# A change to a kernel

A Trainium2 kernel in Tile. Each change is traced through the code before it is run; then its result is given, and at the end why.

## The inputs

From the reference program:

~~~python
D_MODEL = 1024
BATCH = 1
SEQ = 256
DEPTH = 2
CHUNK = 64
Q_BLOCK = 128
P_DIM = 256
MLA_HEADS = 8
MLA_NOPE = 64
MLA_ROPE = 32
MLA_V = 64
Q_LORA = 256
KV_LORA = 256
ROPE_BASE = 10000.0
SB_HEADS = 8
SB_DIM = 64
FOX_HEADS = 16
FOX_DIM = 64
D_FF = ((-(-8 * D_MODEL // 3)) + 255) // 256 * 256
DEEPNORM_ALPHA = (2.0 * DEPTH) ** 0.25
DEEPNORM_BETA = (8.0 * DEPTH) ** -0.25
N_EVEN = (DEPTH + 1) // 2
N_ODD = DEPTH // 2
IN_A = Q_LORA + KV_LORA + MLA_ROPE
IN_B = 3 * SB_HEADS * SB_DIM
IN_C = 3 * FOX_HEADS * FOX_DIM + FOX_HEADS
MIX_A = MLA_HEADS * MLA_V + SB_HEADS * SB_DIM
MIX_C = FOX_HEADS * FOX_DIM
DEPTH_2 = 1
D_MIX = D_MODEL
RET_HEADS = 4
RET_DK = 128
RET_DV = 128
RET_CHUNK = 128
NSA_HEADS = 8
NSA_KV_GROUPS = 2
NSA_HPG = NSA_HEADS // NSA_KV_GROUPS
NSA_DH = 64
CMP_LEN = 32
CMP_STRIDE = 16
CMP_HID = 256
SEL_BLOCK = 64
SEL_TOPN = 16
WINDOW = 512
FORCED_SCORE = 1e9
ROPE_THETA = 10000.0
PEER_HEADS = 8
PEER_NKEYS = 128
PEER_TOPK = 16
PEER_DQ = 256
def setup_inputs(seed=0):
    out = dict(first_inputs(seed))
    for name, value in second_inputs(seed + 1).items():
        if name != "x":
            out[name + "_2"] = value
    return out
def setup_inputs(seed=0):
    import zlib
    import numpy as np
    out = dict(_drawn_inputs(seed))
    spreads = {}
    factors = {'a_q_norm': 8.0,
     'a_kv_norm': 8.0,
     'ple_b_gate': 8.0,
     'b_ada_2': 3.448,
     'g_norm_mix_2': 8.0,
     'pe_cmp_k_2': 8.0,
     'pe_cmp_v_2': 8.0,
     'w_cmp_k1_2': 3.569,
     'b_cmp_k1_2': 8.0,
     'w_cmp_k2_2': 3.546,
     'b_cmp_v1_2': 40.966,
     'g_norm_ffn_2': 7.647,
     'g_norm_final_2': 7.789}
    for name, (base, spread) in spreads.items():
        noise = np.random.default_rng([zlib.crc32(name.encode()), seed]).standard_normal(out[name].shape)
        drawn = base * np.exp(spread * noise) if base else spread * noise
        out[name] = __import__('jax').numpy.asarray(drawn.astype(out[name].dtype))
    for name, factor in factors.items():
        out[name] = (out[name] * factor).astype(out[name].dtype)
    return out
~~~

## The kernel

This version passes the check below. Parts that the changes do not touch are left out, as marked.

~~~python
import math
from contextlib import ExitStack
import numpy as np
import concourse.bass as bass
import concourse.tile as tile
from concourse import mybir
F32 = mybir.dt.float32
F32R = mybir.dt.float32r
BF = mybir.dt.bfloat16
U32 = mybir.dt.uint32
AF = mybir.ActivationFunctionType
ALU = mybir.AluOpType
# ... lines 13 to 18 left out
D = 1024
# ... lines 20 to 33 left out
ROWS = ["ln1g0", "ln1b0", "ln2g0", "ln2b0", "pleb0", "ln1g1", "ln1b1", "ln2g1", "ln2b1", "pleb1",
# ... lines 35 to 118 left out
def prep(z):
# ... lines 120 to 151 left out
    for l in range(2):
# ... lines 153 to 155 left out
        ch = np.zeros((2, 6, 128, 2048), np.float32)
# ... lines 157 to 168 left out
    sp = np.split(w, np.cumsum([512, 512, 512, 512, 512, 128, 128, 128, 128, 128, 128]), axis=1)
# ... lines 170 to 183 left out
    dn = z["peer_down_2"][0].reshape(64, 2, 128, 8, 128).transpose(0, 4, 1, 3, 2)
# ... lines 185 to 193 left out
        for nm in ("ln1", "ln2"):
# ... lines 195 to 205 left out
    rows = np.zeros((len(ROWS), D), np.float32)
    for l in range(2):
        for nm in ("ln1", "ln2"):
# ... lines 209 to 221 left out
def build(tc, nc, I, out, dbg=None):
    P = 128
    es = ExitStack()
    cp = es.enter_context(tc.tile_pool(name="cp", bufs=1))
    wp = es.enter_context(tc.tile_pool(name="wp", bufs=1))
    xp = es.enter_context(tc.tile_pool(name="xp", bufs=2))
    sp = es.enter_context(tc.tile_pool(name="sp", bufs=4))
    ps = es.enter_context(tc.tile_pool(name="ps", bufs=4, space=PSUM))
    dr = es.enter_context(tc.tile_pool(name="dr", bufs=1, space=DRAM))
    cnt = [0]
    def nm(s):
        cnt[0] += 1
        return f"{s}_{cnt[0]}"
# ... lines 235 to 242 left out
    def C(k, rows=P):
# ... lines 244 to 254 left out
    modT = cp.tile([P, 4, 8], F32, name="modT")
    def raw(src, n):
        r = wp.tile([P, 2048], F32, tag="wr", name=nm("wr"), bufs=4)
        nc.sync.dma_start(r[:, :n], src)
        return r
    def load(src, n, part, lo_eng=None, before=None, behind=None):
# ... lines 261 to 267 left out
        parts = []
        for o in range(0, n, part):
            hi = wp.tile([P, 1024], F32R, tag="wh", name=nm("wh"), bufs=4)
            lo = wp.tile([P, 1024], F32R, tag="wl", name=nm("wl"), bufs=4)
            eng = dve if lo_eng is None else lo_eng[(o // part) % len(lo_eng)]
            i = act.copy(hi[:, :part], r[:, o:o + part])
            j = eng.tensor_sub(lo[:, :part], r[:, o:o + part], hi[:, :part].bitcast(F32))
            if behind:
                first = behind.pop(0) if isinstance(behind, list) else behind
# ... lines 277 to 297 left out
    def after(inst, prev):
        if prev is not None:
            tc.add_manual_dep(inst.ins, prev.ins.name,
                              mybir.DependencyInfo(mybir.DependencyClass.NoSync, mybir.DependencyReason.DATA),
                              reason="order")
    def mm(o, l, r, start, stop):
        pe.matmul(o, l, r, start=start, stop=stop)
# ... lines 305 to 307 left out
        mm(o, lh, rh, start=first, stop=False)
        mm(o, lh, rl, start=False, stop=False)
        mm(o, ll, rh, start=False, stop=last)
# ... lines 311 to 314 left out
        if dbg is not None and key in dbg:
# ... lines 316 to 331 left out
    def token_major(T, srcs, widths_kc, n, cb, K=8, hook=None, tail=0, before=None, lo_eng=None, behind=None,
                    between=None):
        banks = [acc(), acc()]
        last = []
        k = 0
        for src, kc in zip(srcs, widths_kc):
            for h, l in load(src, kc * n, 2 * n, lo_eng, None if k else before, behind):
                for kk in range(2):
# ... lines 340 to 344 left out
                    else:
                        for tt in range(2):
                            mm3(banks[tt][:, :n], *T(k, tt), h[:, s], l[:, s], k == 0, k == K - 1)
                    k += 1
        for tt in range(2):
            if tt and between:
                between()
            for k, h, l in last:
                mm3(banks[tt][:, :n], *T(k, tt), h, l, k == 0, k == K - 1)
            cb(tt, banks[tt])
    def group8(T, name, n, cb, hook=None, before=None, **how):
        token_major(TX(T), [I[name][0], I[name][1]], [4, 4], n, cb, hook=hook, before=before, **how)
    def feat_pair(T, src=None, bank=None, w=None, by_k=False, between=None):
        b = (bank or acc)()
        w = w or load(src, 2048, 1024)
        for a, k in [(a, k) for k in range(8) for a in range(2)] if by_k else [(a, k) for a in range(2) for k in range(8)]:
            if between and (a, k) == (1, 0):
                between()
# ... lines 363 to 367 left out
    def rstd_of(var, eps, scale, shape, prev=None):
        r = sp.tile(shape, F32, tag="rstd", name=nm("rstd"))
        after(act.activation(r, var, AF.Sqrt, bias=eps, scale=scale), prev)
        dve.reciprocal(r, r)
        return r
    def transposed(src, g=None, b=None, between=None):
        T = T_tiles(range(4))
        ms = [mt().rearrange("p (k t) -> p k t", k=2) for _ in range(4)]
        for tt in range(2):
            if tt and between:
                between()
            for j in range(4):
                for kk in range(2):
                    tr(ms[j][:, kk, tsl(tt)], src[:, tt, tsl(2 * j + kk)])
        if g is None:
            for j in range(4):
                T["last"] = put_hl(*T[j], ms[j])
            return T
        for j0 in (0, 2):
            ts = []
            for j in (j0, j0 + 1):
                t = sp.tile([P, 2, 256], F32, tag="tT", name=nm("tT"), bufs=2)
                for kk in range(2):
                    gc, bc = g[:, 2 * j + kk:2 * j + kk + 1], b[:, 2 * j + kk:2 * j + kk + 1]
                    if j % 2:
                        act.activation(t[:, kk], ms[j][:, kk], AF.Identity, scale=gc, bias=bc)
                    else:
                        dve.tensor_scalar(t[:, kk], ms[j][:, kk], gc, bc, op0=ALU.mult, op1=ALU.add)
                        if j == 0:
                            put_hl(T[j][0][:, kk], T[j][1][:, kk], t[:, kk])
                ts.append(t)
            for j, t in zip((j0, j0 + 1), ts):
                if j:
                    T["last"] = put_hl(*T[j], t)
        return T
    def halves_T(src, g=None, b=None):
        T = T_tiles(range(4))
        ms = []
        def half(tt):
            if not ms:
                ms.extend(mt().rearrange("p (k t) -> p k t", k=2) for _ in range(4))
            for j in range(4):
                for kk in range(2):
                    tr(ms[j][:, kk, tsl(tt)], src[:, tt, tsl(2 * j + kk)])
            for j in range(4):
# ... lines 413 to 419 stand in the diff
                            act.activation(t[:, kk], ms[j][:, kk, tsl(tt)], AF.Identity, scale=gc, bias=bc)
                        else:
                            dve.tensor_scalar(t[:, kk], ms[j][:, kk, tsl(tt)], gc, bc, op0=ALU.mult, op1=ALU.add)
                T["last", tt] = T["last"] = put_hl(h, l, t)
        return T, half
    normed = [None] * 3
    def norm_rows(key):
        return row(key[:3] + "g" + key[3]), row(key[:3] + "b" + key[3])
    def layer_norm(r, grow, brow, between=None):
        parts = (slice(0, 384), slice(384, 768))
        rest = slice(768, D)
        for tt in range(2):
            st = sp.tile([P, 2, 6], F32, tag="st", name=nm("st"), bufs=2)
            mv = sp.tile([P, 3], F32, tag="mv", name=nm("mv"))
# ... lines 434 to 438 left out
            i = act.activation(r[:, tt, rest], r[:, tt, rest], AF.Identity, scale=rs, bias=mv[:, 2:3])
            pool_.tensor_mul(r[:, tt, rest], r[:, tt, rest], grow[:, rest])
            pool_.tensor_add(r[:, tt, rest], r[:, tt, rest], brow[:, rest])
            for s in parts:
                dve.scalar_tensor_tensor(r[:, tt, s], r[:, tt, s], mv[:, 0:1], grow[:, s], op0=ALU.subtract, op1=ALU.mult)
            for s in parts:
# ... lines 445 to 448 left out
        return transposed(r, between=between) if between else None
    def halves(T, name, cb, hook=None, behind=None, between=None):
        for half in range(2):
            token_major(TX(T), [I[name][2 * half], I[name][2 * half + 1]], [4, 4], 512,
                        lambda tt, b, half=half: cb(tt, half, b), hook=None if half else hook,
                        tail=TAIL if half or between else 0, behind=None if half else behind,
                        between=None if half else between)
    def new_x():
        return xp.tile([P, 2, D], F32, tag="x", name=nm("x"))
    def residual(x, r):
# ... lines 459 to 470 stand in the diff
    def PT_tile():
        return Z["ap"].tile([P, 384], F32, tag="PT", name=nm("PT"), bufs=4)
    def transposeP(pt):
        outs = []
        for j in range(2):
            m = mt()
            for b in range(3):
                tr(m[:, tsl(b)], pt[:, j, tsl(b)])
            t = PT_tile()
            if j == 0:
                act.copy(t, m[:, :384])
            else:
# ... lines 483 to 490 stand in the diff
            mx = sp.tile([P, 2], F32, tag="mx", name=nm("mx"))
            dve.reduce_max(mx[:, 0:1], banks[j][:, 0:128], axis=AX.X)
            dve.reduce_max(mx[:, 1:2], banks[j][:, 128:384], axis=AX.X)
            dve.tensor_scalar(mx, mx, -scale, None, op0=ALU.mult)
            for c, s in ((0, slice(0, 128)), (1, slice(128, 384))):
                act.activation(pt[:, j, s], banks[j][:, s], AF.Exp, bias=mx[:, c:c + 1], scale=scale,
                                     accum_out=sm[:, c, j:j + 1])
        dve.reciprocal(sm, sm)
        if gate is not None:
            dve.tensor_mul(sm, sm, gate)
        for j in range(2):
            dve.tensor_scalar(pt[:, j, :128], pt[:, j, :128], sm[:, 0, j:j + 1], None, op0=ALU.mult)
            dve.tensor_scalar(pt[:, j, 128:], pt[:, j, 128:], sm[:, 1, j:j + 1], None, op0=ALU.mult)
        return pt
    def pv(o, PT, v, start=True, stop=True):
        for j in range(2):
            r = o[j * 64:(j + 1) * 64]
            mm(r[:, 0:256], v(0, j), PT[j][:, 0:256], start=start, stop=False)
            mm(r[:, 128:256], v(1, j), PT[j][:, 256:384], start=False, stop=stop)
# ... lines 510 to 512 left out
    def act_set(i, prev=None):
        prev = prev or act.last
        inst = act.add_instruction(mybir.InstLoadActFuncSet(
            name=nc.get_next_instruction_name(), act_func_set_id=i, engine=mybir.EngineType.Activation, ins=[], outs=[]))
        after(inst, prev)
        return inst
    def bmask(pool, k):
        m = pool.tile([P, P], BF, name=nm("mask"))
# ... lines 521 to 523 left out
    def ada_adds(prev):
        while ada["adds"]:
            after(dve.tensor_add(*ada["adds"].pop(0)), prev)
    def ada_chunk(i):
        g, k2 = divmod(i, 4)
        r = raw(I["ada"][i], 2048)
# ... lines 530 to 532 left out
        for kk in range(2):
            k = 2 * k2 + kk
            w = r[:, kk * D:(kk + 1) * D]
            if k == 0:
                after(dve.tensor_scalar(a, w, sc[:, 0:1], None, op0=ALU.mult), ada["gate"])
            else:
                after(dve.scalar_tensor_tensor(a, w, sc[:, k:k + 1], a, op0=ALU.mult, op1=ALU.add), ada["gate"])
        if k2 == 3:
            if g in (0, 3):
                ada_sum(g, a)
            else:
                ada["late"].append((g, a))
    def ada_sum(g, a):
        br = row("bga1" if g == 2 else "bga2") if g in (2, 5) else None
        for hh in range(2):
            m = acc()
            if br is not None:
                mm(m, C("ones"), a[:, csl(hh)], start=True, stop=True)
                ada["adds"].append((ga[:, g // 3, csl(hh)], m, br[:, csl(hh)]))
            else:
                for q in range(4):
                    mm(m[:, q:q + 1], a[:, tsl(hh * 4 + q)], C("ones")[:, 0:1], start=True, stop=True)
                bo = VEC["bada"][0] + g * 8 + hh * 4
                dve.tensor_add(modT[:, {0: 0, 1: 1, 3: 2, 4: 3}[g], hh * 4:(hh + 1) * 4],
                                     m[:, 0:4], vec[:, bo:bo + 4])
# ... lines 558 to 570 left out
    last_ada = []
# ... lines 572 to 578 left out
        (h, lo), (wh, wl) = ple["x"], ple["w"]
        for tt in range(2):
# ... lines 581 to 584 left out
    def ffn_ple(x, l, ada_ids, gb):
        with tc.tile_pool(name=f"ff{l}", bufs=1) as fp:
# ... lines 587 to 589 left out
            T = layer_norm(x, *gb, lambda: ple_proj(0))
# ... lines 591 to 617 left out
            T, half_T = halves_T(r)
            half_T(0)
            ada_sum(*late)
            br = row(f"pleb{l}")
            r2 = new_x()
            mark = ple["mark"] = {}
# ... lines 624 to 646 left out
    T = T_tiles(range(4))
# ... lines 648 to 661 left out
    with tc.tile_pool(name="a0", bufs=1) as hp:
# ... lines 663 to 674 left out
        with tc.tile_pool(name="a0p", bufs=1) as pp0:
# ... lines 676 to 707 left out
                t = pp0.tile([P, 2, 256], F32, tag="tT", name=nm("tT"), bufs=2)
# ... lines 709 to 723 left out
            group8(T, "a_g0", 352, cb0, before=load_x_T,
                   hook={2: lambda: (load_x_T(2), load_x_T(3)), 4: constants_0})
# ... lines 726 to 752 left out
        with tc.tile_pool(name="a0a", bufs=2) as ap:
# ... lines 754 to 827 left out
    T, half_T = halves_T(x)
    mark = ple["mark"]
    with tc.tile_pool(name="a1", bufs=1) as hp:
        load_con(hp, "con1")
        mcaus = bmask(hp, "causal")
# ... lines 833 to 838 left out
        def cbf0(tt, b):
            t = sp.tile([P, 3, 16], F32, tag="lft", name=nm("lft"))
            dve.tensor_add(t[:, 0], b[:, 0:16], bfr[:, 0:16])
            act.activation(t[:, 1], t[:, 0], AF.Abs)
            act.activation(t[:, 1], t[:, 1], AF.Exp, scale=-1.0)
# ... lines 844 to 847 left out
            act.copy(vf[:, tt, 0:384], b[:, 16:400])
        def cbf(o, n):
            def f(tt, b):
                act.copy(vf[:, tt, o:o + n], b[:, :n])
            return f
        half_T(0)
        def rest_T():
            ada_sum(*ada["late"].pop(0))
            half_T(1)
            ada_adds(T["last"])
        group8(T, "c_g0", 400, cbf0, tail=8, between=rest_T,
               behind=[(None, mark["x", 0])] * 2 + [(None, mark["b", 1]), (None, mark["x", 1])])
        group8(T, "c_g1", 384, cbf(384, 384))
        m = mt()[:32]
        mm(m[:, 0:256], lf[:, 0], C("cumu"), start=True, stop=False)
        mm(m[:, 128:256], lf[:, 1], C("cumu")[:, :128], start=False, stop=True)
# ... lines 864 to 869 left out
        def proj(j):
            b = feat_pair(T, I["c_qk"][j])
            qk = hp.tile([66, 2, 2, 256], F32, tag="qk", name=nm("qk"), bufs=2)
            for a in range(2):
                o, i = qk[0:64, a].rearrange("p s t -> p (s t)"), b[a * 64:(a + 1) * 64]
                if a == 0:
                    act.copy(o, i)
# ... lines 877 to 880 left out
        def fox_logits(j):
            qk = QK.pop(j)
            PS[j] = softmax_pair(lambda a: qk[:, a, 0], lambda a: qk[:, a, 1], 0.125, mcaus)
# ... lines 884 to 890 left out
        for j in range(7):
            if j < 6:
                proj(j + 2)
            else:
                group8(T, "c_g2", 256, cbf(768, 256))
            PT = transposeP(PS.pop(j))
            fox_logits(j + 1)
            fox_pv(j, PT)
        r = new_x()
        gb = norm_rows("ln11")
        ple_half(1, 0)
        halves(oT, "c_out", residual(x, r),
# ... lines 903 to 908 stand in the diff
    with tc.tile_pool(name="a2", bufs=1) as hp:
        Z["ap"] = hp
        load_con(hp, "conM")
        mcaus = bmask(hp, "causal2")
        for i, g in ((0, "gmix"), (1, "gffn")):
            dve.scalar_tensor_tensor(am[:, i], modT[:, 2 * i + 1], 1.0, V(g), op0=ALU.add, op1=ALU.mult)
        mark = ple["mark"]
        T, half_T = halves_T(ple["xn"], am[:, 0], modT[:, 0])
        half_T(0)
        def rope_tm(b, nh, d, cc, s_):
            A = hp.tile([P, 512], F32, tag="ropeA", name=nm("rA"), bufs=2)[:, :nh * d].rearrange("p (h d) -> p h d", h=nh)
# ... lines 920 to 922 left out
            dve.tensor_mul(A, bv, cc[:, None, :].to_broadcast([P, nh, d]))
            dve.tensor_mul(Bt[:, :, :hd], bv[:, :, hd:], s_[:, None, :hd].to_broadcast([P, nh, hd]))
            dve.tensor_mul(Bt[:, :, hd:], bv[:, :, :hd], s_[:, None, hd:].to_broadcast([P, nh, hd]))
            return A, Bt
# ... lines 927 to 929 left out
        gate = hp.tile([P, 2, 24], F32, name="gate")
        nqr = hp.tile([P, 2, 512], F32, tag="m4b", name="nqr")
        sg = hp.tile([P, 2, 512], F32, name="sg")
        rqk = [hp.tile([P, 2, 512], F32, tag=f"rqk{i}", name=f"rqk{i}") for i in range(2)]
        rv = hp.tile([P, 2, 512], F32, name="rv")
        def cbm0(tt, b):
            A, Bt = rope_tm(b, 6, 64, ctab("nsac", tt), ctab("nsas", tt))
            for d in range(2):
                pool_.tensor_add(kvc[:, 0, tt, :, d], A[:, 0:2], Bt[:, 0:2])
            pool_.tensor_add(ksw[:, tt].rearrange("p a (g d) -> p (a g) d", g=2), A[:, 2:6], Bt[:, 2:6])
        def cbm1(tt, b):
            for d in range(2):
                act.copy(kvc[:, 1, tt, :, d], b[:, 0:128].rearrange("p (g d) -> p g d", g=2))
            act.copy(vsw[:, tt].rearrange("p a n -> p (a n)"), b[:, 128:384])
            act.activation(gate[:, tt], b[:, 384:408], AF.Sigmoid)
        def cbm2(tt, b):
            A, Bt = rope_tm(b, 8, 64, ctab("nsac", tt), ctab("nsas", tt))
            pool_.tensor_add(nqr[:, tt].rearrange("p (h d) -> p h d", h=8), A, Bt)
        def cbm3(tt, b):
            act.activation(sg[:, tt], b, AF.Silu)
        def cbrope(dst):
            def f(tt, b):
                A, Bt = rope_tm(b, 4, 128, ctab("retc", tt), ctab("rets", tt))
                pool_.tensor_add(dst[:, tt].rearrange("p (h d) -> p h d", h=4), A, Bt)
            return f
        def cbv(tt, b):
            act.copy(rv[:, tt], b)
        def tr4(dst, srcs):
# ... lines 958 to 960 left out
            act.copy(dst, m[:, :len(srcs) * 128])
# ... lines 962 to 991 left out
        def hidden_sum(n):
            four = hp.tile([P, 256], F32, tag="hid4", name=nm("hid4"))
            act.copy(four, HID[n])
            b = mt()[:32, :256]
            mm(b, C("fold"), four, start=True, stop=True)
            hid = hp.tile([32, 256], F32, tag="hid", name=nm("hid"))
            dve.tensor_add(hid, b, mrow[:32, 256 * (n + 1):256 * (n + 2)])
            act.activation(hid, hid, AF.Gelu_apprx_tanh)
            HID[n] = hid
        HT = {}
        def compressed_T(n):
            hid = HID[n]
            hidT = hp.tile([P, 2, 128], F32, tag="hidT", name=nm("hidT"))
            m = mt()
            for a in range(2):
                pe.transpose(m[:, a * 32:(a + 1) * 32], hid[:, tsl(a)], C("ident")[:32, :32])
            for a in range(2):
                act.copy(hidT[:, a].rearrange("p (g j n) -> p g j n", g=2, j=4),
                               m[:, a * 32:(a + 1) * 32].rearrange("p (g n) -> p g n", g=2)[:, :, None, :].to_broadcast([P, 2, 4, 16]))
            HT[n] = hidT
        def compressed(n):
            hidT = HT[n]
            w2 = hp.tile([P, 2, 64], F32, tag="cw2", name=nm("cw2"))
            nc.sync.dma_start(w2.rearrange("p a n -> p (a n)"), I["cw2" + "kv"[n]])
            m = mt()
            if n == 0:
                for g in range(2):
                    for k in range(2):
                        mm(m[g * 64:(g + 1) * 64, :128], w2[:, k], hidT[:, k], start=(k == 0), stop=(k == 1))
                for j in range(4):
                    dve.tensor_mul(kcb[:, j], m[:, :128], C("cblk")[:, tsl(j)])
            else:
                for k in range(2):
                    mm(m[:, :64], hidT[:, k], w2[:, k], start=(k == 0), stop=(k == 1))
                for j in range(4):
                    for g in range(2):
                        dve.tensor_scalar(vcb[:, j, g * 64:(g + 1) * 64], m[:, :64],
                                                C("csel")[:, 4 * g + j:4 * g + j + 1], None, op0=ALU.mult)
        gv = gate.rearrange("p t (g j c) -> p t g j c", g=2, c=3)
        CS = {}
        def cmp_logits(tt):
            m = mt()[:, :128]
            for j in range(4):
                mm(m, nqT[:, j, tsl(tt)], kcb[:, j], start=(j == 0), stop=(j == 3))
            s = hp.tile([P, 8, 16], F32, tag="cs", name=nm("cs"), bufs=2)
            dve.tensor_add(s, m.rearrange("p (h n) -> p h n", h=8),
                                 C("cmask")[:, None, tt * 16:(tt + 1) * 16].to_broadcast([P, 8, 16]))
            mx = sp.tile([P, 8], F32, tag="cmx", name=nm("cmx"))
            dve.reduce_max(mx, s, axis=AX.X)
            dve.tensor_scalar(mx, mx, -1e20, None, op0=ALU.max)
            dve.tensor_sub(s, s, mx[:, :, None].to_broadcast([P, 8, 16]))
            act.activation(s, s, AF.Exp, scale=0.125)
            sm = sp.tile([P, 8], F32, tag="csm", name=nm("csm"))
# ... lines 1045 to 1048 left out
            dve.tensor_mul(smv, smv, gv[:, tt, :, :, 0])
            dve.tensor_mul(s, s, sm[:, :, None].to_broadcast([P, 8, 16]))
            CS[tt] = s
        def cmp_T():
            m = mt()
            for tt in range(2):
                tr(m[:, tsl(tt)], CS[tt].rearrange("p h n -> p (h n)"))
            act.copy(pcT, m[:, :256])
        oT = T_tiles(range(2), hp)
        PS, OB = {}, {}
# ... lines 1059 to 1065 stand in the diff
                OB[j] = acc()[:, :256]
            pv(OB[j], PT, lambda kb, a: vsw[:, kb, br, a * 64:(a + 1) * 64], start=br == 0, stop=False)
            if br == 1:
                mm(OB[j], vcb[:, j], pcT, start=False, stop=True)
                finish_pair(oT, j, OB.pop(j))
        rT = []
        y = None
        py = []
        def ret_T(i):
            rT.append(hp.tile([P, 4, 256], F32, tag=f"m4{'ab'[i]}", name=nm("rT")))
            for j2 in range(2):
                tr4(rT[i][:, 2 * j2:2 * j2 + 2].rearrange("p a t -> p (a t)"),
                    [rqk[i][:, tt, tsl(2 * j2 + a)] for a in range(2) for tt in range(2)])
        RS = {}
        def ret_scores(h_):
            m = mt()
            mm(m[:, 0:256], rT[1][:, h_, :128], rT[0][:, h_], start=True, stop=True)
            mm(m[:, 256:384], rT[1][:, h_, 128:], rT[0][:, h_, 128:], start=True, stop=True)
# ... lines 1084 to 1090 left out
        def ret_pv(h_):
            s, t = tsl(h_), RS.pop(h_)
            mm(py[0][:, s], t[:, 0:128], rv[:, 0, s], start=True, stop=True)
            mm(py[1][:, s], t[:, 128:256], rv[:, 0, s], start=True, stop=False)
            mm(py[1][:, s], t[:, 256:384], rv[:, 1, s], start=False, stop=True)
        def ret_norm():
            y = hp.tile([P, 2, 512], F32, tag="rqk0", name="y")
            for tt in range(2):
                st = sp.tile([P, 4, 6], F32, tag="rst", name=nm("rst"), bufs=2)
                mv = sp.tile([P, 4, 2], F32, tag="rmv", name=nm("rmv"), bufs=2)
# ... lines 1101 to 1115 left out
                        tr(m[:, tsl(2 * a + tt)], y[:, tt, tsl(2 * j2 + a)])
                put_hl(*oT[2 + j2], m.rearrange("p (a t) -> p a t", a=2))
        group8(T, "m_g0", 384, cbm0, tail=8, between=lambda: half_T(1),
               behind=[(None, mark["x", 0]), (None, mark["n", 0]), (None, mark["b", 1]), (None, mark["x", 1])])
        group8(T, "m_g1", 408, cbm1)
        blocks(0)
# ... lines 1122 to 1138 stand in the diff
                if extra:
                    extra()
                if u < 7:
                    nsa_logits(u + 1)
                nsa_pv(u, PT)
            return f
        def first():
            compressed(1)
            PT = transposeP(PS.pop(0))
            cmp_logits(0)
# ... lines 1149 to 1155 stand in the diff
            return lambda: [ret_scores(h) for h in hs]
        group8(T, "m_g6", 512, cbm3, hook={2: scores(0, 1), 4: step(6), 6: scores(2, 3)})
        py += [acc(), acc()]
        for h_ in range(4):
            ret_pv(h_)
        y = ret_norm()
        step(7)()
        xm = new_x()
        act_set(3)
        def cbo(tt, half, b):
            t = hp.tile([P, 512], F32, tag="ropeA", name=nm("mo"), bufs=2)
            mark["b", tt] = dve.tensor_mul(t, b, ga[:, 0, csl(half)])
            mark["x", tt] = dve.tensor_add(xm[:, tt, csl(half)], t, x[:, tt, csl(half)])
            square_sum(xm, tt, half)
            if half:
# ... lines 1171 to 1184 stand in the diff
    def block():
# ... lines 1186 to 1208 stand in the diff
            make(eng)
    def down_steps():
        e, b = nxt[0], acc()
        nxt[0] += 1
        A = store[e] = keep()
        for a in range(2):
            h, l = made.pop(0)
            for k in range(8):
                xh, xl = T[k // 2]
                mm3(b[:, a * 256:(a + 1) * 256], h[:, tsl(k)], l[:, tsl(k)], xh[:, k % 2], xl[:, k % 2], k == 0, k == 7)
                if k == 7:
                    freed.append(now[0])
                    if a:
                        act.activation(A, b, AF.Gelu_apprx_tanh)
                yield
    run = [None, 0]
    def fill(n, eng, lag):
        now[0] += 1
        feed(eng, lag)
        for _ in range(n):
            if run[1] == 0:
                if nxt[0] == NST:
# ... lines 1231 to 1234 left out
    def more_down():
        e, w = nxt[0], load(I["dn"][nxt[0]], 2048, 1024)
        nxt[0] += 1
        A = store[e] = block()
        act.activation(A, feat_pair(T, bank=mt, w=w), AF.Gelu_apprx_tanh)
    Gd = dr.tile([16, P, P, 16], F32, name="Gd")
    dve.on = True
    with tc.tile_pool(name="rp", bufs=1) as rp:
# ... lines 1243 to 1249 stand in the diff
        iu = block().bitcast(U32).rearrange("p (a h s k) -> p a h s k", a=2, h=8, s=2)
        slotw = rp.tile([P, P], F32, name="slotw")
        slotb = rp.tile([P, 2, P, 4], BF, name="slotb")
        slotp = rp.tile([P, P, 3, 4], BF, name="slotp")
        iota1 = rp.tile([P, P], BF, name="iota1")
        iota4 = rp.tile([P, 16, 4], BF, name="iota4")
        oh2 = xp.tile([P, 2, 16, 128], BF, tag="x", name="oh2")
        cand = xp.tile([P, 8, 112], F32, tag="row", name="cand", bufs=2)
        L2 = xp.tile([P, 2, 8, P], BF, tag="row", name="L2", bufs=2)
        def top16(rows):
            for v, vout, iout in rows:
                dve.max(vout[:, 0:8], v)
            for v, vout, iout in rows:
                dve.max_index(iout[:, 0:8], vout[:, 0:8], v)
            for v, vout, iout in rows:
                dve.match_replace(v, vout[:, 0:8], v, -3e38)
            for v, vout, iout in rows:
                dve.max(vout[:, 8:16], v)
            for v, vout, iout in rows:
                dve.max_index(iout[:, 8:16], vout[:, 8:16], v)
        def query(c, w):
            q = block()
            act.copy(q, feat_pair(T, w=w, by_k=c == 0))
            return q.rearrange("p (a t) -> p a t", a=2)
        def scores(c, q):
            m = mt()
            for tt in range(2):
                for p_ in range(2):
                    mm(m[:, tsl(tt * 2 + p_)], q[:, p_, tsl(tt)], sk[c // 2][:, tsl(2 * (c % 2) + p_)], start=True, stop=True)
            S = block()
            act.copy(S, m)
            return S.rearrange("p (a b n) -> p a b n", a=2, b=2)
        def key_rows(c, S):
            return [(S[:, tt, p_], vals[:, tt, c, p_], iu[:, tt, c, p_]) for tt in range(2) for p_ in range(2)]
        def pair_rows(tt, c, n=1):
            v, o = vals[:, tt, c:c + n], cand[:, c:c + n]
            dve.tensor_add(o[:, :, 0:64].rearrange("p h (a b) -> p h a b", a=4),
                           v[:, :, 0, 0:4, None].to_broadcast([P, n, 4, 16]),
                           v[:, :, 1, None, :].to_broadcast([P, n, 4, 16]))
            dve.tensor_add(o[:, :, 64:112].rearrange("p h (a b) -> p h a b", a=12),
                           v[:, :, 0, 4:16, None].to_broadcast([P, n, 12, 4]),
# ... lines 1291 to 1297 stand in the diff
            dve.tensor_sub(w, tv, tv[:, :, 0:1].to_broadcast([P, 8, 16]))
            act.activation(w, w, AF.Exp)
            ab_ = block().bitcast(U32).rearrange("p (a n) -> p a n", a=4)
            abf = rp.tile([P, 5, 128], BF, tag="abf", name=nm("abf"))
            j = tj.rearrange("p h k -> p (h k)")
# ... lines 1303 to 1310 left out
            dve.tensor_mul(abf[:, 1::2], abf[:, 1::2], far[:, None, :].to_broadcast([P, 2, 128]))
            dve.tensor_add(abf[:, 0:4:2], abf[:, 0:4:2], abf[:, 1::2])
            fill(6, dve, 1)
            ohs = []
            for p_ in range(2):
                oh = oh2[:, p_]
# ... lines 1317 to 1325 stand in the diff
            dve.reduce_sum(sm, w, axis=AX.X)
            dve.reciprocal(sm, sm)
            dve.tensor_mul(w, w, sm[:, :, None].to_broadcast([P, 8, 16]))
            for n in (8, 4, 2):
                for oh in ohs:
                    dve.tensor_add(oh[:, 0:n], oh[:, 0:n], oh[:, n:2 * n])
                fill(4, dve, 1)
            for p_, oh in enumerate(ohs):
                dve.tensor_add(ev[:, p_].rearrange("p h k -> p (h k)"), oh[:, 0], oh[:, 1])
            return ev
        def slots_T(tt, ev):
# ... lines 1337 to 1339 left out
            act.copy(slotw, m[:, 256:384])
            act.copy(slotb, m[:, :256].rearrange("p (a t) -> p a t", a=2)[:, :, :, None].to_broadcast([P, 2, P, 4]))
            four = [P, P, 4]
            rest = ev[:, 0].rearrange("p h k -> p (h k)")
            dve.tensor_copy(slotp[:, :, 0], slotw[:, :, None].to_broadcast(four))
            dve.tensor_sub(rest, slotw, slotp[:, :, 0, 0])
            dve.tensor_copy(slotp[:, :, 1], rest[:, :, None].to_broadcast(four))
            dve.tensor_sub(slotp[:, :, 2], rest[:, :, None].to_broadcast(four), slotp[:, :, 1])
        def gen_chunk(ch):
            stg = rp.tile([P, P, 16], F32, tag="stg", name=nm("stg"), bufs=2)
            for q8 in range(2):
                t = (ch % 8) * 16 + q8 * 8
                L = L2[:, q8]
                R = rp.tile([P, 8, P], BF, tag="R", name=nm("R"), bufs=2)
                for i, o in ((0, L), (1, R)):
                    dve.tensor_tensor(o.rearrange("p t (n d) -> p t n d", d=4),
                                      iota1.rearrange("p (n d) -> p n d", d=4)[:, None].to_broadcast([P, 8, 32, 4]),
                                      slotb[:, i, t:t + 8][:, :, None, :].to_broadcast([P, 8, 32, 4]), op=ALU.is_equal)
                for q4 in range(2):
                    q = slice(4 * q4, 4 * q4 + 4)
                    Lw = rp.tile([P, 4, 3, P], BF, tag="Lw", name=nm("Lw"), bufs=2)
                    dve.tensor_mul(Lw.rearrange("p t j (n d) -> p t j n d", d=4),
                                   L[:, q].rearrange("p t (n d) -> p t n d", d=4)[:, :, None].to_broadcast([P, 4, 3, 32, 4]),
                                   slotp[:, t + 4 * q4:t + 4 * q4 + 4][:, :, :, None, :].to_broadcast([P, 4, 3, 32, 4]))
                    m = mt()
                    for i in range(4):
                        for j in range(3):
                            mm(m[:, tsl(i)], R[:, 4 * q4 + i], Lw[:, i, j], start=j == 0, stop=j == 2)
                    o = 8 * q8 + 4 * q4
# ... lines 1369 to 1376 stand in the diff
            freed.extend([now[0]] * 2)
            if c == 0:
                dve.tensor_copy(iota1, C("iota"))
                dve.tensor_copy(iota4, C("iota")[:, 0:16, None].to_broadcast([P, 16, 4]))
            else:
                Ss[c - 1] = scores(c - 1, qs.pop(c - 1))
            feed(pool_, 0)
            if c:
                top16(key_rows(c - 1, Ss.pop(c - 1)) + (pair_rows(0, c - 2) if c > 1 else []))
        fill(16, pool_, 0)
        S7 = scores(7, qs.pop(7))
# ... lines 1388 to 1390 left out
        for tt in range(2):
# ... lines 1392 to 1398 left out
            ev = slots(tt)
            if tt:
                Ax = xp.tile([P, 4, 512], F32, tag="x", name="Ax")
                spare.extend(Ax[:, i] for i in range(4))
            fill(14, dve, 1)
# ... lines 1404 to 1409 stand in the diff
    dve.on = False
    dve.on = False
    for _ in range(2):
        more_down()
    mp_ = es.enter_context(tc.tile_pool(name="mp", bufs=2))
# ... lines 1415 to 1454 stand in the diff
            square_sum(xf, tt, half)
        ss = sp.tile([P, 1], F32, tag="ss", name=nm("ss"))
        dve.tensor_add(ss, sqs[:, tt, 0:1], sqs[:, tt, 1:2])
        rs = rstd_of(ss, eps6, 1.0 / D, [P, 1])
        for half in range(2):
            s = csl(half)
            dve.tensor_mul(xg[:, tt, s], xf[:, tt, s], gfin[:, s])
            if half:
                act.activation(xg[:, tt, s], xg[:, tt, s], AF.Copy, scale=rs)
# ... lines 1464 to 1478 left out
~~~

## The check

Each version is built for the chip and then run in the instruction-level simulator with its race detector on. The run must end, and the outputs must be finite and agree with the reference within bounds. A version can fail by a data race, a semaphore race, a deadlock, NaN or inf, wrong values, a read of memory that it has not written, or a refusal by the build. The simulator fills memory that was never written with NaN and refuses most reads of bytes that still belong to an earlier tile. Tile gives a tile its slot at its first write; tiles of one tag take their slots in the order in which the code first writes them, while other ready work may be reordered; a deadlock over slots is found when the kernel is built.

## Change 1, to the kernel above

~~~diff
--- before.py
+++ after.py
@@ -413,7 +413,9 @@
                 h, l = (o[:, :, tsl(tt)] for o in T[j])
                 t = ms[j][:, :, tsl(tt)]
                 if g is not None:
-                    t = sp.tile([P, 2, 128], F32, tag="tH", name=nm("tH"), bufs=4)
+                    if j % 2 == 0:
+                        tt2 = sp.tile([P, 2, 256], F32, tag="tT", name=nm("tT"), bufs=2)
+                    t = tt2[:, j % 2].rearrange("p (k t) -> p k t", k=2)
                     for kk in range(2):
                         gc, bc = g[:, 2 * j + kk:2 * j + kk + 1], b[:, 2 * j + kk:2 * j + kk + 1]
                         if kk:
@@ -459,12 +461,19 @@
         def cb(tt, half, b):
             dve.scalar_tensor_tensor(r[:, tt, csl(half)], x[:, tt, csl(half)], ROOT2, b, op0=ALU.mult, op1=ALU.add)
         return cb
-    def logits(q, k, mask):
+    def logits(q, k, mask, rows=128):
         banks = [mt(), mt()]
-        for qs, n in ((0, 128), (128, 256)):
-            for j in range(2):
-                mm(banks[j][:, qs:qs + n], q(j)[:, qs:qs + 128], k(j)[:, :n], start=qs == 0, stop=False)
+        parts = ((0, 128), (128, 256))
+        def product(j, qs, n):
+            mm(banks[j][:, qs:qs + n], q(j)[:, qs:qs + 128], k(j)[:, :n], start=qs == 0, stop=False)
+        if rows == 64:
+            for qs, n in parts:
+                for j in range(2):
+                    product(j, qs, n)
         for j in range(2):
+            if rows != 64:
+                for qs, n in parts:
+                    product(j, qs, n)
             for o in (0, 256):
                 mm(banks[j][:, o:o + 128], identb, mask, start=False, stop=o > 0)
         return banks
@@ -483,8 +492,8 @@
                 dve.tensor_copy(t, m[:, :384])
             outs.append(t)
         return outs
-    def softmax_pair(q, k, scale, mask, gate=None):
-        banks = logits(q, k, mask)
+    def softmax_pair(q, k, scale, mask, gate=None, rows=128):
+        banks = logits(q, k, mask, rows)
         pt = Z["ap"].tile([P, 2, 384], F32, tag="P", name=nm("P"), bufs=2)
         sm = sp.tile([P, 2, 2], F32, tag="sm", name=nm("sm"))
         for j in range(2):
@@ -903,6 +912,24 @@
                hook={5: lambda: PS.update(t=transposeP(PS.pop(7))), 7: lambda: (fox_pv(7, PS.pop("t")), act_set(3))})
     x = ffn_ple(r, 1, list(range(12, 24)), gb)
     layers.close()
+    NST = 28
+    order = [("pq", c, a) for c in range(8) for a in range(2)] + [("dn", e, a) for e in range(NST) for a in range(2)]
+    raws, made, freed, now = {}, [], [], [0]
+    def fetch(n):
+        for key, e, a in order[:2 * n]:
+            if (key, e) not in raws:
+                raws[key, e] = raw(I[key][e], 2048)
+    def make(eng, first=None):
+        fetch(2)
+        key, e, a = order.pop(0)
+        r = raws[key, e][:, a * 1024:(a + 1) * 1024]
+        if a:
+            raws.pop((key, e))
+        hi = wp.tile([P, 1024], F32R, tag="wh", name=nm("wh"), bufs=4)
+        lo = wp.tile([P, 1024], F32R, tag="wl", name=nm("wl"), bufs=4)
+        act.copy(hi, r)
+        after(eng.tensor_sub(lo, r, hi.bitcast(F32)), first)
+        made.append((hi, lo))
     am = cp.tile([P, 2, 8], F32, name="am")
     def ctab(k, tt):
         return C(k).rearrange("p (t d) -> p t d", t=2)[:, tt]
@@ -1059,7 +1086,7 @@
         def nsa_logits(u):
             j, br = divmod(u, 2)
             PS[u] = softmax_pair(lambda a: nqT[a * 64:(a + 1) * 64, j], lambda a: kswT[a * 64:(a + 1) * 64, br], 0.125,
-                                 mcaus, gate=gv[:, :, :, j, 1 + br])
+                                 mcaus, gate=gv[:, :, :, j, 1 + br], rows=64)
         def nsa_pv(u, PT):
             j, br = divmod(u, 2)
             if br == 0:
@@ -1122,17 +1149,15 @@
         group8(T, "m_g2", 512, cbm2)
         hidden(0)
         blocks(1)
-        hidden_sum(0)
         tr4(kswT.rearrange("p a t -> p (a t)"), [ksw[:, tt, a] for a in range(2) for tt in range(2)])
         for j2 in range(2):
             tr4(nqT[:, 2 * j2:2 * j2 + 2].rearrange("p a t -> p (a t)"),
                 [nqr[:, tt, tsl(2 * j2 + a)] for a in range(2) for tt in range(2)])
+        hidden_sum(0)
         hidden(1)
-        compressed_T(0)
         nsa_logits(0)
         hidden_sum(1)
-        compressed(0)
-        compressed_T(1)
+        compressed_T(0)
         def step(u, extra=None):
             def f():
                 PT = transposeP(PS.pop(u))
@@ -1149,7 +1174,7 @@
             cmp_logits(1)
             nsa_logits(1)
             nsa_pv(0, PT)
-        group8(T, "m_g3", 512, cbrope(rqk[0]), hook={2: first, 6: step(1, cmp_T)})
+        group8(T, "m_g3", 512, cbrope(rqk[0]), hook={1: lambda: (compressed(0), compressed_T(1)), 2: first, 6: step(1, cmp_T)})
         group8(T, "m_g4", 512, cbrope(rqk[1]), hook={2: step(2), 4: lambda: ret_T(0), 6: step(3)})
         group8(T, "m_g5", 512, cbv, hook={2: step(4), 4: lambda: ret_T(1), 6: step(5)})
         def scores(*hs):
@@ -1171,14 +1196,13 @@
                 mark["n", tt], _ = rms_rows(xm, x, tt)
         halves(oT, "m_out", cbo, hook={4: lambda: ret_out(y)})
     dump("x4", xm)
-    T, half_T = halves_T(x, am[:, 1], modT[:, 2])
+    for first in (mark["x", 0], mark["n", 0]):
+        make(dve, first)
+    T = transposed(x, am[:, 1], modT[:, 2], between=lambda: ada_sum(5, last_ada[0]))
+    ada_adds(T["last"])
     x = xm
-    half_T(0)
-    ada_sum(5, last_ada[0])
-    half_T(1)
-    ada_adds(T["last"])
     pp = es.enter_context(tc.tile_pool(name="pp", bufs=1))
-    NE, NA, NST = 64, 24, 28
+    NE, NA = 64, 24
     store = {}
     nxt = [0]
     spare = []
@@ -1186,23 +1210,6 @@
         return pp.tile([P, 512], F32, tag="A", name=nm("A"), bufs=NA)
     def keep():
         return spare.pop(0) if spare else block()
-    order = [("pq", c, a) for c in range(8) for a in range(2)] + [("dn", e, a) for e in range(NST) for a in range(2)]
-    raws, made, freed, now = {}, [], [], [0]
-    def fetch(n):
-        for key, e, a in order[:2 * n]:
-            if (key, e) not in raws:
-                raws[key, e] = raw(I[key][e], 2048)
-    def make(eng, first=None):
-        fetch(2)
-        key, e, a = order.pop(0)
-        r = raws[key, e][:, a * 1024:(a + 1) * 1024]
-        if a:
-            raws.pop((key, e))
-        hi = wp.tile([P, 1024], F32R, tag="wh", name=nm("wh"), bufs=4)
-        lo = wp.tile([P, 1024], F32R, tag="wl", name=nm("wl"), bufs=4)
-        act.copy(hi, r)
-        after(eng.tensor_sub(lo, r, hi.bitcast(F32)), first)
-        made.append((hi, lo))
     def feed(eng, lag):
         while order and freed and freed[0] <= now[0] - lag:
             freed.pop(0)
@@ -1243,7 +1250,7 @@
         sk = [block() for _ in range(4)]
         for i, s in enumerate(sk):
             nc.sync.dma_start(s, I["sk"][:, csl(i)])
-        idx = rp.tile([P, 2, 8, 2, 16], BF, name="idxf")
+        idx = rp.tile([P, 2, 16, 8, 4], BF, name="idxf")
         vals = block().rearrange("p (a h s k) -> p a h s k", a=2, h=8, s=2)
         tv = rp.tile([P, 8, 16], F32, name="tv")
         tj = rp.tile([P, 8, 16], U32, name="tj")
@@ -1291,7 +1298,8 @@
                            v[:, :, 1, None, 0:4].to_broadcast([P, n, 12, 4]))
             return [(cand[:, i], tv[:, i], tj[:, i]) for i in range(c, c + n)]
         def slots(tt):
-            dve.tensor_copy(idx[:, tt], iu[:, tt])
+            for p_ in range(2):
+                act.copy(idx[:, p_], iu[:, tt, :, p_].rearrange("p h r -> p r h")[:, :, :, None].to_broadcast([P, 16, 8, 4]))
             ev = block()[:, 0:384].rearrange("p (a h k) -> p a h k", a=3, h=8)
             w = ev[:, 2]
             fill(8, dve, 1)
@@ -1317,9 +1325,8 @@
                 dve.tensor_tensor(oh.rearrange("p r (a b) -> p r a b", b=4),
                                   abf[:, 2 * p_].rearrange("p (a b) -> p a b", b=4)[:, None].to_broadcast([P, 16, 32, 4]),
                                   iota4[:, :, None, :].to_broadcast([P, 16, 32, 4]), op=ALU.is_equal)
-                oh4 = oh.rearrange("p r (h k) -> p r h k", h=8)
-                ix = idx[:, tt, :, p_].rearrange("p h r -> p r h")
-                dve.tensor_mul(oh4, oh4, ix[:, :, :, None].to_broadcast([P, 16, 8, 16]))
+                oh4 = oh.rearrange("p r (h k d) -> p (r h) k d", h=8, d=4)
+                dve.tensor_mul(oh4, oh4, idx[:, p_].rearrange("p r h d -> p (r h) d")[:, :, None].to_broadcast([P, 128, 4, 4]))
                 ohs.append(oh)
                 fill(9, dve, 1)
             sm = sp.tile([P, 8], F32, tag="psm", name=nm("psm"))
@@ -1369,8 +1376,10 @@
                     act.copy(stg[:, :, o:o + 4], m.rearrange("p (t e) -> p e t", t=4))
                     fill(4 if q4 else 3, dve, 2)
             nc.sync.dma_start(Gd[ch], stg)
-        for first in (mark["x", 0], mark["n", 0], mark["n", 1], T["last"]):
-            make(dve, first)
+            if ch >= 14:
+                act.copy(Gl[:, ch - 14], stg[:, 0:8])
+        for _ in range(2):
+            make(dve, T["last"])
         qs, Ss = {}, {}
         for c in range(8):
             qs[c] = query(c, [made.pop(0), made.pop(0)])
@@ -1404,6 +1413,8 @@
             slots_T(tt, ev)
             fill(10, dve, 1)
             for ch in range(8):
+                if tt and ch == 6:
+                    Gl = sp.tile([P, 2, 256], F32, tag="tT", name="Gl", bufs=2)[:, 0].rearrange("p (c e t) -> p c e t", c=2, e=8)
                 gen_chunk(8 * tt + ch)
         while nxt[0] < NST or run[1]:
             fill(1, dve, 0)
@@ -1415,40 +1426,38 @@
     upb = [[acc(), acc()], [acc(), acc()]]
     G = None
     gfin = row("gfin")
-    tails = []
     def up(e, ph, pl, u, a, tt, half):
         mm3(upb[tt][half], ph[:, a, tsl(tt)], pl[:, a, tsl(tt)], u[a][0][:, csl(half)], u[a][1][:, csl(half)],
             e == 0 and a == 0, e == NE - 1 and a == 1)
     for e in range(NE):
         if e % 4 == 0:
             G = mp_.tile([P, 16, 8, 16], F32, tag="sg", name=nm("G"), bufs=3)
-            nc.sync.dma_start(G, Gd[:, :, 2 * e:2 * e + 8, :].rearrange("c p e t -> p c e t"))
+            c0 = 16 if e else 14
+            nc.sync.dma_start(G[:, :c0], Gd[:c0, :, 2 * e:2 * e + 8, :].rearrange("c p e t -> p c e t"))
         if nxt[0] < NE and nxt[0] <= e + 1:
             more_down()
         A = store.pop(e)
         pt = mp_.tile([P, 2, 256], F32, tag="pt", name=nm("pt"))
         for a in range(2):
-            dve.tensor_mul(pt[:, a].rearrange("p (c t) -> p c t", c=16),
-                                 A[:, a * 256:(a + 1) * 256].rearrange("p (c t) -> p c t", c=16),
-                                 G[:, :, (2 * e + a) % 8, :])
+            for c in ((slice(0, 16),) if e >= 4 else (slice(0, 14), slice(14, 16))):
+                dve.tensor_mul(pt[:, a].rearrange("p (c t) -> p c t", c=16)[:, c],
+                               A[:, a * 256:(a + 1) * 256].rearrange("p (c t) -> p c t", c=16)[:, c],
+                               Gl[:, :, (2 * e + a) % 8] if c.start else G[:, c, (2 * e + a) % 8])
         ph = mp_.tile([P, 2, 256], F32R, tag="ph", name=nm("ph"))
         pl = mp_.tile([P, 2, 256], F32R, tag="pl", name=nm("pl"))
         put_hl(ph, pl, pt)
         u = load(I["up"][e], 2048, 1024)
-        if e < NE - 2:
+        if e < NE - 1:
             for a in range(2):
                 for tt in range(2):
                     for half in range(2):
                         up(e, ph, pl, u, a, tt, half)
-        else:
-            tails.append((e, ph, pl, u))
     act_set(3)
     xf, xg = new_x(), new_x()
     for tt in range(2):
         for half in range(2):
-            for pair in tails:
-                for a in range(2):
-                    up(*pair, a, tt, half)
+            for a in range(2):
+                up(e, ph, pl, u, a, tt, half)
             s = csl(half)
             dve.tensor_mul(xf[:, tt, s], upb[tt][half], ga[:, 1, s])
             dve.tensor_add(xf[:, tt, s], xf[:, tt, s], x[:, tt, s])
~~~

### Trace

1. Hunks in order.
 - `halves_T`: tag "tH" (4 x 1 KiB) is replaced by half of a "tT" tile in `sp`.
 - `logits`/`softmax_pair`: a `rows` switch sets the product order in two `mt()` banks.
 - `order`, `fetch`, `make` and `NST` move up, ahead of a2.
 - `nsa_logits` passes `rows=64`.
 - `hidden_sum(0)`, `compressed_T(0)`, `compressed(0)` and `compressed_T(1)` move; hook key 1 is added to m_g3.
 - The last `halves_T` becomes `transposed(..., between=...)`, with two `make` calls ahead of it.
 - `idx` becomes [P,2,16,8,4], filled by ScalarE and read in `oh4`.
 - `Gl` holds expert rows 0..7 of chunks 14 and 15; the first G load takes 14 chunks.
 - `tails` shrinks to the single last `e`.

2. `halves_T`. At j=0 `tt2` is a [P,2,256] tile, and `tt2[:, 0]` splits to [P,2,128], equal to the shape of `ms[j][:, :, tsl(tt)]`. j=1 takes the other half. j=2 opens a second tile and j=3 shares it. Is `tt2` ever unbound? j starts at 0 on every call to `half`, so no. Call tt=1 asks for a third tile, which waits for the `put_hl` of j=0 and of j=1 in call 0, and these depend on nothing later.

3. `logits`. For rows=128 and j=0, product (0,128) starts with start=True and clears the bank's bits on its quadrants. Product (128,256) writes columns 128..383 with the bits clear, so it overwrites. Masks then add on 0..127 and 256..383. Bank 1 repeats this with its own start. The PSUM page of the Trainium skill gives clearing per bank and quadrant, and each j has its own bank, so neither group disturbs the other. Could row tiles collide? With rows=64 the operands of j=0 and j=1 begin at partitions 0 and 64, but they write `banks[0]` and `banks[1]`. Different banks close the question.

4. The a2 reordering. The order is now `hidden_sum(0)`, `hidden(1)`, `nsa_logits(0)`, `hidden_sum(1)`, `compressed_T(0)`. Tag "hid" is allocated from `hp` with bufs=1, and the second hid is written before the code reads the first in `pe.transpose(m[...], hid[:, tsl(a)], ...)`. Is that a slot deadlock?
 The first write of hid 1 is `dve.tensor_add(hid, b, mrow...)`, which waits for the release of hid 0, that is, for the transposes of `compressed_T(0)`. Those transposes need hid 0 after its Gelu, `ident`, and a free `mt` bank. None of them needs hid 1.
 On TensorE the instruction ahead is `mm(b, C("fold"), four)`. It needs `four`, from ScalarE, whose "hid4" slot was freed by fold 0.

5. Could the bank for `m` close that cycle? b of `hidden_sum(1)` stays live until the blocked add. The logits banks are two more, freed by the maxima and Exps that stand earlier. That is three banks, with the fourth of `bufs=4` left for `m` (assuming `mt` takes the pool default; its definition is left out). HID[1]'s bank, if it is an `mt` bank, is freed by `act.copy(four, HID[n])`, which is ahead of everything blocked.
 ScalarE: if its order is kept, Gelu of hid 1 precedes the hidT copy, but the transposes need neither. The sequence is transposes, hid 1 add, Gelu, hidT copy, which is acyclic. DVE has nothing behind the add that the transposes need. The inversion costs time only.

6. The remaining compressed pieces. "hidT" has one slot: hidT 0 is written in `compressed_T(0)`, read by `compressed(0)` at hook 1, and only then does `compressed_T(1)` write hidT 1. "cw2" is used by `compressed(0)` and then by `compressed(1)` inside `first` at hook 2. `kcb` is written at hook 1 and read by `cmp_logits(0)` at hook 2. HT[1] exists before `compressed(1)`. Would key 1 be called? The dispatch lines are left out, but keys 5 and 7 are used elsewhere with calls whose results are needed, so odd k is served.

7. `hidden_sum(0)` after the three `tr4` calls. HID[0] stays live over them; `tr4` takes one bank at a time and its `act.copy(dst, ...)` frees it. HID[0]'s reader needs no result of `tr4`. `nsa_logits(0)` still follows both nqT and kswT.

8. Moved `make`. The first two calls run with order[:4], giving raws pq 0 and pq 1, so two "wr" tiles out of 4. They write two wh/wl pairs. Prior holders are the m_out weights, read by matmuls already issued. `mark["x", 0]` and `mark["n", 0]` are set in `cbo`, which `halves` has run. `transposed` takes no weights, so holding two pairs blocks nothing. The later two calls bring `made` to 4, as before. `for first in` rebinds `first` after the hook has used that function.

9. `transposed(x, am[:, 1], modT[:, 2], between=...)`. Each of the four banks gets tt=0, then `ada_sum(5, ...)` in two `acc()` banks, then tt=1. j=0 stores through `put_hl` per kk; j=1, 2 and 3 store under `if j:`. All four T pairs are written and `T["last"]` is set for `ada_adds`. The "tT" tiles for j=2 and 3 wait for the puts of 0 and 1, which do not depend on them. The source is the old `x`, and `x = xm` follows.

10. `idx`. `iu[:, tt, :, p_]` is [P, h, r]; it is permuted to r h and broadcast over 4, which matches `idx[:, p_]` at [P,16,8,4]. Values lie below 128 and are exact in bf16. ScalarE reads uint32 here; its page says FP32 internally, and the Trainium skill does not list forbidden SBUF input types for it. That leaves some risk.
 `oh4`: 128 = 8·4·4; (r h) merges because r steps 128 = 8·16. The element at (h, k, d) is multiplied by idx[r, h], the same number as before for all sixteen slots of h. Rewriting `idx` for tt=1 is ordered behind the reads of tt=0 by tracked dependencies. The tile grows by 1 KiB; the total cannot be formed from the printed lines.

11. `Gl`. It is bound at tt=1, ch=6, before `gen_chunk(14)`, whose closure reads it. 256 elements = 2·8·16. The copy takes `stg[:, 0:8]`, [P,8,16], into `Gl[:, 0]`, then `Gl[:, 1]` for chunk 15. Both follow the eight q-blocks that fill stg. No later "tT" request is printed.
 Reads: e=0..3 give (2e+a)%8 = 0..7, the same experts as 2e..2e+8 at e=0. `slice(0,14).start` is 0, so G is used; `slice(14,16).start` is 14, so Gl is used. Shapes are [P,14,16] and [P,2,16]. Are unwritten G columns 14..15 read? Only the e=0 tile lacks them, and its readers e=0..3 take the slice to 14. At e=4, c0 is 16 and the single slice(0,16) applies.

12. Tail. e=63 skips the loop's `up`; after the loop e, ph, pl and u still belong to 63. Each tt, half gets a=0 and 1, with stop at a=1. e=62 is now accumulated in the loop. Every term is counted once.

13. Weighing. No fault was followed to a failure. The riskiest new access is the second "hid" write ahead of the read of the first; it closes because the transposes `pe.transpose(m[:, a * 32:(a + 1) * 32], hid[:, tsl(a)], ...)` need nothing that comes from hid 1. Smaller doubts remain on the uint32 ScalarE read and 1 KiB of space. The forecast is that the version should pass.

Verdict before the run: it passes the check (chance of passing: 83 in 100).

### Result

The version passed the check. It also gave the right result on a Trainium2 chip.

## Why change 1 passed

A near version read memory that it had not written, or went out of bounds:

~~~text
RuntimeError: Attempt to read data for sbuf tensor ga_77 (id: 9) accessed memory that's uninitialized
~~~

From that version to this one:

~~~diff
--- before.py
+++ after.py
@@ -1200,4 +1200,5 @@
         make(dve, first)
     T = transposed(x, am[:, 1], modT[:, 2], between=lambda: ada_sum(5, last_ada[0]))
+    ada_adds(T["last"])
     x = xm
     pp = es.enter_context(tc.tile_pool(name="pp", bufs=1))
~~~

The rewritten end of a2 must still produce the second half of `ga`. `ada_sum(5, last_ada[0])` does not write it. For g = 5 it multiplies into two `acc()` banks and only queues `ada["adds"].append((ga[:, g // 3, csl(hh)], m, br[:, csl(hh)]))`, with 5 // 3 = 1. The writes `dve.tensor_add(*ada["adds"].pop(0))` exist only once `ada_adds` runs. The kept line `ada_adds(T["last"])`, after `transposed` has run its `between`, drains both halves. The tail then reads `ga[:, 1, s]` in `dve.tensor_mul(xf[:, tt, s], upb[tt][half], ga[:, 1, s])`.

The near version differs only by lacking that line. No printed later call drains the queue, so `ga[:, 1]` would be unwritten. The message names `ga_77` as uninitialized; the reading instruction is not named, and it is likely this multiply. The earlier read, `ga[:, 0, csl(half)]`, concerns the other half. The rule that memory must be written before it is read comes from the stated check and the message; that the write is queued comes from the code.

The early `hid` request also held, since the transposes that free hid 0 need nothing from hid 1.

The trace in hindsight. The forecast was right, but the write of `ga[:, 1]` was not traced. Step 9 touched it only with "`T["last"]` is set for `ada_adds`", without following the queue to the tail read.

Step 8 is false in "giving raws pq 0 and pq 1, so two "wr" tiles out of 4": the second `fetch(2)` sees an entry of pq 2, so three are fetched. Step 11 is false in "the eight q-blocks that fill stg": 2 x 2 gives four.

Steps 5 and 6 rested on left-out definitions of `mt` and of the hook dispatch. The result settles the uint32 ScalarE read and the space doubt of step 10.

To carry over. When a change rewrites a sequence around a helper that only queues its writes, find the call that drains the queue and check that it follows the last queuing and precedes the first read of the target.
